# A change to a kernel

A Trainium2 kernel in raw Bass. Each change is traced through the code before it is run; then its result is given, and at the end why.

## The inputs

From the reference program:

~~~python
D_MODEL = 1024
BATCH = 1
SEQ = 128
DEPTH = 2
DEC_BATCH = 1
DEC_SEQ = 256
PAST_LEN = 128
GRID_W = 64
CHUNK = 128
EPS = 1e-6
A_GROUPS = 8
A_GROUP_DIM = 64
A_WIDTH = A_GROUPS * A_GROUP_DIM
B_HEADS = 8
B_QK_DIM = 64
B_V_DIM = 2 * B_QK_DIM
B_QK_WIDTH = B_HEADS * 2 * B_QK_DIM
B_WIDTH = B_HEADS * B_V_DIM
ROPE_THETA = 10000.0
ROPE_AXIS_DIM = B_QK_DIM // 2
ROPE_FREQS = ROPE_AXIS_DIM // 2
C_GROUPS = 4
C_GROUP_DIM = 128
C_WIDTH = C_GROUPS * C_GROUP_DIM
N_BRANCHES = 3
SPLIT_SIZES = (A_WIDTH, A_WIDTH, B_QK_WIDTH, B_QK_WIDTH, B_WIDTH, C_WIDTH, N_BRANCHES * D_MODEL)
IN_COLS = A_WIDTH * 2 + B_QK_WIDTH * 2 + B_WIDTH + C_WIDTH + N_BRANCHES * D_MODEL
N_EXPERTS = 16
N_EXPERT_GROUPS = 4
EXPERTS_PER_GROUP = N_EXPERTS // N_EXPERT_GROUPS
TOP_K = 2
D_EXPERT = 512
kernel_name = "hybrid_flow_prefix_diffattn_gmlp_fnet_moe"
_drawn_inputs = setup_inputs
def setup_inputs(seed: int = 0) -> dict:
    key = jax.random.key(seed)
    ks = iter(jax.random.split(key, 40))
    f32 = jnp.float32
    def nrm(shape, scale=1.0):
        return jax.random.normal(next(ks), shape, f32) * scale
    D = D_MODEL
    return {
        'x_prompt': nrm((BATCH, SEQ, D)),
        'x_sample': nrm((DEC_BATCH, DEC_SEQ, D)),
        'cache_k': nrm((DEC_BATCH, DEPTH, PAST_LEN, B_HEADS, 2 * B_QK_DIM)),
        'cache_v': nrm((DEC_BATCH, DEPTH, PAST_LEN, B_HEADS, B_V_DIM)),
        'c': nrm((DEC_BATCH, D)),
        'c_ctx': nrm((D,)),
        'w_mod': nrm((DEPTH, D, 6 * D), 0.1 * D ** -0.5),
        'b_mod': nrm((DEPTH, 6 * D), 0.02),
        'norm1_w': 1.0 + nrm((DEPTH, D), 0.02),
        'norm2_w': 1.0 + nrm((DEPTH, D), 0.02),
        'w_in': nrm((DEPTH, D, IN_COLS), D ** -0.5),
        'a_norm_w': 1.0 + nrm((DEPTH, A_WIDTH), 0.02),
        'a_w_s': nrm((DEPTH, A_GROUPS, CHUNK, CHUNK), CHUNK ** -0.5),
        'a_b_s': 1.0 + nrm((DEPTH, A_GROUPS, CHUNK), 0.1),
        'q_norm_w': 1.0 + nrm((DEPTH, B_QK_DIM), 0.02),
        'k_norm_w': 1.0 + nrm((DEPTH, B_QK_DIM), 0.02),
        'lambda_qk': nrm((DEPTH, 4, B_QK_DIM), 0.1),
        'subln_w': 1.0 + nrm((DEPTH, B_V_DIM), 0.02),
        'w_br_a': nrm((DEPTH, A_WIDTH, D), A_WIDTH ** -0.5),
        'w_br_b': nrm((DEPTH, B_WIDTH, D), B_WIDTH ** -0.5),
        'w_br_c': nrm((DEPTH, C_WIDTH, D), C_WIDTH ** -0.5),
        'w_out': nrm((DEPTH, D, D), D ** -0.5),
        'router_w': nrm((D, N_EXPERTS), D ** -0.5),
        'router_b': nrm((N_EXPERTS,), 0.01),
        'w_e_gate': nrm((DEPTH, N_EXPERTS, D, D_EXPERT), D ** -0.5),
        'w_e_up': nrm((DEPTH, N_EXPERTS, D, D_EXPERT), D ** -0.5),
        'w_e_down': nrm((DEPTH, N_EXPERTS, D_EXPERT, D), D_EXPERT ** -0.5),
    }
def setup_inputs(seed=0):
    import zlib
    import numpy as np
    out = dict(_drawn_inputs(seed))
    spreads = {}
    factors = {'cache_k': 3.346,
     'cache_v': 2.938,
     'norm1_w': 2.834,
     'norm2_w': 8.0,
     'a_norm_w': 8.0,
     'a_b_s': 8.0,
     'q_norm_w': 8.0,
     'k_norm_w': 2.8,
     'lambda_qk': 8.0,
     'subln_w': 8.0,
     'router_b': 6.254}
    for name, (base, spread) in spreads.items():
        noise = np.random.default_rng([zlib.crc32(name.encode()), seed]).standard_normal(out[name].shape)
        drawn = base * np.exp(spread * noise) if base else spread * noise
        out[name] = __import__('jax').numpy.asarray(drawn.astype(out[name].dtype))
    for name, factor in factors.items():
        out[name] = (out[name] * factor).astype(out[name].dtype)
    return out
~~~

## The kernel

This version passes the check below. Parts that the changes do not touch are left out, as marked.

~~~python
import math
import concourse.bass as bass
from concourse import mybir
F32 = mybir.dt.float32
F32R = mybir.dt.float32r
I32 = mybir.dt.int32
ACT = mybir.ActivationFunctionType
ALU = mybir.AluOpType
AX = mybir.AxisListType
P = 128
DEPTH = 2
D = 1024
NT = 3
T = NT * P
KD = D // P
W = 512
# ... lines 17 to 21 left out
NE = 16
EG = 4
RAW = 6
RING = 3
RING_MOE = 6
# ... lines 27 to 33 left out
W_IN_ORDER = [2, 3, 8, 4, 5, 1, 0, 6, 7]
BRANCHES = [("a", 0, 4), ("c", 2, 4), ("b", 1, 8)]
PAIRS_W_IN = 4 * len(W_IN_ORDER)
PAIRS_BR = sum(2 * (4 + s // 2) for _, _, s in BRANCHES)
# ... lines 38 to 44 stand in the diff
        USES.append(("gate", _g, _h, 4))
        USES.append(("br", _name, _h, _s // 2))
USES += [("gate", BRANCHES[2][1], h, 4) for h in range(2)]
USES += [("br", "b", h, 4) for h in range(2)]
# ... lines 49 to 53 left out
def lay_stream():
# ... lines 55 to 57 left out
    def add_pairs(names):
        for name in names:
            chunks.append(("pair", len(low)))
# ... lines 61 to 77 left out
CHUNKS, LOW, _DENSE, _MOE = lay_stream()
DENSE0, DENSE_CHUNK0 = [p for p, _ in _DENSE], [c for _, c in _DENSE]
MOE0, MOE_CHUNK0 = [p for p, _ in _MOE], [c for _, c in _MOE]
# ... lines 81 to 113 left out
R_MERGED = R_YB + HEADS
R_NORM2 = R_MERGED + KD
R_LOGITS = R_NORM2 + KD
R_BACK = R_LOGITS + 1
# ... lines 118 to 124 stand in the diff
    full_even=KD, full_odd=KD, hT_hi=2 * KD, hT_ready=2 * KD,
    aux_ready=AUX_ROUNDS, aux_free=AUX_ROUNDS,
    in_evac=N_IN, gate_evac=3 * 6, br_evac=3 * 6, out_evac=2,
    v_sumsq=1, v_meansq=1, v_root=1, vn_done=1, ya_tok=1, ya_hi=4, ya_ready=4,
# ... lines 129 to 137 left out
    pick_ready=NE, idx_acc=NE, idx_ready=NE, pickT_ready=NE, X_acc=NE + 1, xe_hi=NE + 1, xe_ready=NE + 1,
    gathered0=16 * NE // 2, gathered1=16 * NE // 2, silu_done=NE,
    a_done=NE, eT_acc=NE, eT_hi=NE, eT_ready=NE, out_hi=NE, out_ready=NE,
# ... lines 141 to 149 left out
def build(nc, io):
    sems = {}
    def sem(name):
        if name not in sems:
            sems[name] = nc.alloc_semaphore(name)
        return sems[name]
    def at(name, l, k):
        return l * PER[name] + CREDIT.get(name, 0) + k
    top = [(nc.sbuf_base + 63) // 64 * 64]
    def place(name, shape, dt, offset=None):
# ... lines 160 to 169 left out
    raw = place("raw", [P, RAW, 2, W], F32)
# ... lines 171 to 177 left out
    wxh = place("wxh", [P, RING_MOE, 2, W], F32R, wh_at)
    wxl = place("wxl", [P, RING_MOE, 2, W], F32R, wl_at)
# ... lines 180 to 222 left out
    xeT = place("xeT", [P, 2, 2, KD, P], F32R, r_ya + 8192)
    xeT1 = place("xeT1", [P, 2, KD, P], F32R, r_uv)
    eaT = place("eaT", [P, 2, 4, P], F32R, r_uv + 8192)
# ... lines 226 to 231 left out
    oes = [place("oe_even", [P, 2, D], F32R, r_ya), place("oe_odd", [P, 2, D], F32R, r_z)]
    oe = oes[0]
    sg = place("sg", [P, W], F32, r_kc)
    ae = place("ae", [P, W], F32, r_kc + 2048)
# ... lines 236 to 244 left out
    slot_gate = place("slot_gate", [P, 4], F32)
# ... lines 246 to 278 left out
    ps = nc.alloc_psum_tensor("ps", [P, 8, W], F32)
# ... lines 280 to 284 left out
    w_eg = io["w_e_gate"].rearrange("l e k n -> (l e k) n")
    w_eu = io["w_e_up"].rearrange("l e k n -> (l e k) n")
    w_ed = io["w_e_down"].rearrange("l e k n -> (l e k) n")
# ... lines 288 to 313 left out
    def is_expert(e, n):
        return isinstance(e, int) and e == n
    landed = [sem(f"chunk_landed{i}") for i in range(RAW)]
    def landed_at(c):
        return 16 * (c // RAW + 1)
    def released(c):
        kind, which = CHUNKS[c]
        return dict([LOW[which]]) if kind == "pair" else {"mod_used": MOD_COUNT[which]}
    def use_end(l, u):
        return DENSE0[l] + sum(use[3] for use in USES[:u + 1])
    CHUNKS_EXPERT = PAIRS_EXPERT
    def used_at(l, e, q):
        return e * PAIRS_EXPERT + (MOE0[l] + q + 1)
    def lo_at(l, e, q):
        if q < 0:
            q, e = q + PAIRS_EXPERT, e - 1
        name, value = LOW[MOE0[l] + q]
        per = sum(1 for i in range(PAIRS_EXPERT) if (i in POOL_Q) == (name == "lo_pool"))
        return name, e * per + value
    def expert_chunk(l, e, j):
        c = MOE_CHUNK0[l] + j
        return c % RAW, e * (16 * (CHUNKS_EXPERT // RAW)) + landed_at(c)
    def sync_program(sp):
        def split(l, e, j):
            name, value = lo_at(l, e, j)
            sp.wait_ge(sem(name), value)
# ... lines 340 to 349 left out
        def small_loads(l):
# ... lines 351 to 358 left out
            for dst, src in rows:
                sp.dma_start(dst, src).then_inc(sem("small_in"), 16)
            for dst, src in ((dft_lat, io["t_dft_lat"]), (dft_pr, io["t_dft_pr"]), (dft_ch, io["t_dft_ch"])):
                sp.dma_start(dst[tuple([slice(None)] * len(dst.shape))], src).then_inc(sem("dft_in"), 16)
        for n in MOD_FRONT:
            for half in range(2):
                if MOD_CHUNK[0, n, half] == RAW:
                    for t in range(NT):
                        src = io["x_prompt"][0, :, :] if t == 0 else io["x_sample"][0, (t - 1) * P:t * P, :]
                        sp.dma_start(x[:, t, :], src).then_inc(sem("x_in"), 16)
                load_mod(0, n, half)
        for l in range(DEPTH):
            p = DENSE0[l]
            for kind, which, half, pairs in USES:
                for k in range(pairs):
                    c = PAIR_CHUNK[p]
                    if kind == "in":
                        load(c, w_in, l * D + 2 * P * k, which * W)
                    elif kind == "gate":
                        load(c, w_in, l * D + 2 * P * k, IN_COLS - 3 * D + which * D + half * W)
                    elif kind == "br":
                        load(c, w_br[which], l * pairs * 2 * P + 2 * P * k, half * W)
                    else:
                        load(c, w_out, l * D + 2 * P * k, half * W)
                    p += 1
                    if p == DENSE0[l] + RAW:
                        if l == 0:
                            for dst, src in const_loads():
                                sp.dma_start(dst, src).then_inc(sem("const_in"), 16)
                        else:
                            sp.wait_ge(sem("x_ready"), at("x_ready", l, 0))
                        small_loads(l)
            for b in beside_router(l):
# ... lines 392 to 412 stand in the diff
                    sp.wait_ge(sem(f"over_dve{l}"), over_at("dve", e, b, OVER_DVE["pick"] if i == 0 else OVER_DVE[f"c{i - 1}"]))
                    src = (w_eg, w_eg, w_eu, w_eu, w_ed, w_ed)[i]
                    row = (l * NE + e) * (D if i < 4 else W) + (i % 2 * W if i < 4 else 0)
                    col = 0 if i < 4 else (i % 2) * W
                    sp.dma_start(raw[:, 0:2, :, :].rearrange("p c k n -> p (c k) n"), src[bass.ds(row, 4 * P), col:col + W].rearrange("(k p) n -> p k n", p=P)
                                 ).then_inc(sem(f"over_dma{l}"), 16)
            second_pass(sp, l, turn)
        for t in range(NT):
            sp.wait_ge(sem("x_ready"), at("x_ready", DEPTH - 1, t + 1))
            dst = io["y_prompt"][0, :, :] if t == 0 else io["y_sample"][0, (t - 1) * P:t * P, :]
            sp.dma_start(dst, x[:, t, :]).then_inc(sem("y_out"), 16)
        sp.wait_ge(sem("y_out"), 16 * NT)
    def tensor_program(pe):
        T3 = ((0, 0), (0, 1), (1, 0))
        def mm3(out, act_hl, w_hl, start, stop):
            for n, (i, j) in enumerate(T3):
                ins = pe.matmul(out, act_hl[i], w_hl[j], start=start and n == 0, stop=stop and n == 2)
            return ins
        def wait_pair(p):
            pe.wait_ge(sem(LOW[p][0]), LOW[p][1])
        def transpose(out, in_, **kw):
            n = in_.shape[0]
            return pe.transpose(out, in_, ident[0:n, 0:n])
# ... lines 436 to 438 left out
        def mod_part(l, n, half, bank):
            if in_own_buffer(l, n, half):
                slot, count = own_slot(l, n, half)
                pe.wait_ge(sem(f"own_landed{slot}"), 16 * count)
                w = own[slot]
            else:
                c = MOD_CHUNK[l, n, half]
                for i in range(2):
                    pe.wait_ge(landed[(c + i) % RAW], landed_at(c + i))
# ... lines 448 to 466 left out
        def gates_before(l, n, g):
            return 2 * GATE_BLOCKS.index((l, n)) + g
# ... lines 469 to 480 left out
        def block_gate(blocks, n, g, bank=2):
            i = [m for _, m in blocks].index(n)
            l = blocks[i][0]
            pe.wait_ge(sem("gate_done"), gates_before(l, n, g))
            spread_gate(l, n, i % 2, bank, g)
# ... lines 486 to 496 left out
        for l in range(DEPTH):
# ... lines 498 to 567 left out
                        last.then_inc(sem("pair_used"), 1)
# ... lines 569 to 584 left out
                    last.then_inc(sem("pair_used"), 1)
# ... lines 586 to 592 left out
                pe.sem_inc(sem("pair_used"), 2)
# ... lines 594 to 630 left out
                    pe.wait_ge(sem("gate_done"), gates_before(l, 4, 1))
                    spread_gate(l, 5, 1, 0, 1)
                elif p == 67:
                    pe.wait_ge(sem("gate_done"), gates_before(l, 5, 2))
# ... lines 635 to 778 left out
            blocks = beside_router(l)
            more = l + 1 < DEPTH
# ... lines 781 to 868 left out
            def token_sums(e, k, out):
                pe.wait_ge(sem("pick_ready"), at("pick_ready", l, 1) + e)
                for t in range(NT):
                    last = pe.matmul(out, pick[:, k % 2, t, :], tokens_r[:, t, :], start=t == 0, stop=t == NT - 1)
                last.then_inc(sem("idx_acc"), 1)
            def rows_landed(e, k):
                pe.wait_ge(sem(f"gathered{k % 2}"), (e - k % 2) * 8 + at(f"gathered{k % 2}", l, 16))
            def turn_rows(k, half, bank):
                for i in range(4):
                    last = transpose(ps[:, bank, i * P:(i + 1) * P], xg[:, k % 2, half * W + i * P:half * W + (i + 1) * P])
                return last
            def combine(count, c, parts):
                t, half = c // 2, c % 2
                if not (isinstance(count, int) and count < 2):
                    pe.wait_ge(sem("comb_done"), at("comb_done", l, -1) + count)
                for n, odd in enumerate(parts):
                    for s in range(2):
# ... lines 886 to 942 stand in the diff
            if more:
                part(11, 0)
                block_gate(blocks, 10, 1)
            pe.wait_ge(sem("slot_done"), at("slot_done", l, 1))
            rows_landed(0, 0)
            for half in range(2):
                turn_rows(0, half, 3 + half).then_inc(sem("X_acc"), 1)
            if more:
                part(11, 1)
                pe.wait_ge(sem("gate_done"), gates_before(l, 11, 0))
            else:
# ... lines 954 to 964 stand in the diff
                def wait_dve(k):
                    pe.wait_ge(over_dve, over_at("dve", e, b, k))
                def chunk(i):
                    wait_dve(OVER_DVE[f"c{i}"])
                    for k in range(4):
                        s = (xeT1 if i < 4 else eaT)
                        j = k + (4 * (i % 2) if i < 4 else 0)
                        last = mm3(ps[:, (2, 2, 3, 3, 4, 5)[i], :], (s[:, 0, j, :], s[:, 1, j, :]),
# ... lines 973 to 991 left out
                for c in range(6):
                    wait_dve(OVER_DVE["out_lo"] if c < 2 else OVER_DVE["part"] + c - 2)
# ... lines 994 to 998 left out
    def scalar_program(act):
        chain = Chain(act, "act_chain")
        link = chain.link
        def hi(p):
            c = PAIR_CHUNK[p]
            act.wait_ge(landed[c % RAW], landed_at(c))
            if p >= RING:
                act.wait_ge(sem("pair_used"), p - RING + 1)
            act.activation(wh[:, p % RING, :, :], raw[:, c % RAW, :, :], ACT.Copy
                           ).then_inc(sem("hi_done"), 1)
# ... lines 1009 to 1026 left out
        def gate_row(l, n, bank, g):
            act.wait_ge(sem("gate_acc"), 2 * GATE_BLOCKS.index((l, n)) + g + 1)
            act.activation(gbc[:, n // 10, g, (n % 2) * W:(n % 2 + 1) * W], ps[:, bank, :], ACT.Copy
                           ).then_inc(sem("gate_done"), 1)
# ... lines 1031 to 1047 left out
        for dst, src in first_loads():
# ... lines 1049 to 1057 left out
        for l in range(DEPTH):
# ... lines 1059 to 1098 left out
            def norm_full(which, r0, k):
# ... lines 1100 to 1103 left out
                for g, c in ((0, slice(0, P)), (1, slice(P, T))):
                    ins = act.activation(full[:, 1, c], ps[:, 6 + (r0 + k) % 2, c], ACT.Identity,
                                         scale=scl[:, which, k, g:g + 1], bias=shf[:, which, k, g:g + 1])
# ... lines 1107 to 1120 left out
            def evac(u):
                kind, which, half, _ = USES[u]
                act.wait_ge(sem("pair_used"), use_end(l, u))
                base = bank_of(u)
                src = ps[:, base:base + NT, :]
# ... lines 1126 to 1257 left out
            def exps(h, i):
                t = (1, 0, 2)[i]
                act.wait_ge(sem("score_max"), at("score_max", l, 3 * h + max(i, 1) + 1))
                for m in range(MAPS):
                    if t == 0:
                        out, src = e0[h % 2][:, m, :], ps[:, 4 + m, T:4 * P]
                    else:
                        out, src = e12[h % 2][:, t - 1, m, :], ps[:, (4 if t == 1 else 6) + m, 0:T]
# ... lines 1266 to 1288 left out
                    act.wait_ge(sem("pair_used"), use_end(l, AFTER - 1))
# ... lines 1290 to 1349 left out
            blocks = beside_router(l)
            more = l + 1 < DEPTH
# ... lines 1352 to 1366 left out
            act.activation(logT[:, :], ps[0:2 * NE, 4, 0:T], ACT.Copy).then_inc(sem("logit_copied"), 1)
# ... lines 1368 to 1377 left out
            for i in range(2 * NT):
# ... lines 1379 to 1383 left out
                if half:
                    act.wait_ge(sem("aux_free"), at("aux_free", l, r + 1))
                    act.dma_start(h2_rows[t * P:(t + 1) * P, 0:D], h2[:, t, :]).then_inc(sem("h2_out"), 16)
                if not more and i == 3:
                    gate_row(l, 10, 2, 1)
            act.wait_ge(sem("gate_ready"), at("gate_ready", l, 1))
            act.dma_start(h2_rows[:, D:ROW].rearrange("(t p) e -> p t e", p=P), gate[:, :, :]).then_inc(sem("h2_out"), 16)
            if more:
                block_row(blocks, 10)
                gate_row(l, 10, 2, 0)
            else:
                gate_row(l, 11, 2, 0)
                gate_row(l, 11, 2, 1)
            def expert_hi(e, q):
                place, value = expert_chunk(l, e, q)
                act.wait_ge(landed[place], value)
                if isinstance(e, int) and e == 0 and q < RING:
                    act.wait_ge(sem("pair_used"), MOE0[l] - (MOE0[l] - 1 - q) % RING)
                elif not (isinstance(e, int) and e == 0 and q < RING_MOE):
# ... lines 1403 to 1433 stand in the diff
            for half in range(2):
                act.wait_ge(sem("X_acc"), at("X_acc", l, 1 + half))
                act.activation(xeT[:, 0, 0, 4 * half:4 * half + 4, :], ps[:, 3 + half, :].rearrange("p (k n) -> p k n", k=4), ACT.Copy
                               ).then_inc(sem("xe_hi"), 1)
# ... lines 1438 to 1445 stand in the diff
                def wait_pe(k):
                    act.wait_ge(sem(f"over_pe{l}"), over_at("pe", e, b, k))
                def chunk(i):
                    act.wait_ge(sem(f"over_dma{l}"), over_at("dma", e, b, 16 * (i + 1)))
                    wait_pe(OVER_PE["gathered"] if i == 0 else OVER_PE[f"c{i - 1}"])
                    act.activation(wh[:, 0:2, :, :], raw[:, 0:2, :, :], ACT.Copy
                                   ).then_inc(over_act, 1)
                wait_pe(OVER_PE["gathered"])
                act.activation(xeT1[:, 0, :, :], ps[:, 0:2, :].rearrange("p b (k n) -> p (b k) n", k=4), ACT.Copy
# ... lines 1455 to 1458 left out
                act.activation(sg[:, :], ps[:, 2, :], ACT.Silu).then_inc(over_act, 1)
# ... lines 1460 to 1469 left out
    def gpsimd_program(pool):
        def low_parts(first, end):
            for p in range(first, end):
                if LOW[p][0] == "lo_pool":
                    pool.wait_ge(sem("hi_done"), p + 1)
                    pool.tensor_tensor(wl[:, p % RING, :, :], raw[:, PAIR_CHUNK[p] % RAW, :, :],
                                       wh[:, p % RING, :, :].bitcast(F32), ALU.subtract).then_inc(sem("lo_pool"), 1)
        pool.memset(cs[:, :, :], 0.0).then_inc(sem("cs_zero"), 1)
        for l in range(DEPTH):
            low_parts(DENSE0[l], MOE0[l])
            last_row = pool.to_reg(T - 1)
            def fetch_rows(e, k):
                pool.wait_ge(sem("idx_ready"), at("idx_ready", l, 1) + e)
# ... lines 1483 to 1500 stand in the diff
        dve.sem_inc(sem("x_ready"), 1)
        def columns(l, i):
            if i == 0:
                dve.wait_ge(sem("col_acc"), COL_BLOCKS.index((l, 3)) + 1)
                link(dve.tensor_copy(scol[:, :], ps[:, 5, 64:64 + 57]))
                dve.tensor_scalar(subc[:, :], scol[:, 24:25], laminit[:, l, 1:2], None, ALU.mult)
# ... lines 1507 to 1509 left out
            def by_group(first):
                return scol[:, first:first + KD].unsqueeze(2).to_broadcast([P, KD, 2])
            dve.tensor_tensor(shf[:, i, :, :], mc[:, 0, :, :], by_group(25 + 16 * i), ALU.add)
            link(dve.scalar_tensor_tensor(scl[:, i, :, :], mc[:, 1, :, :], 1.0, by_group(33 + 16 * i), ALU.add, ALU.add))
            dve.tensor_tensor(scl[:, i, :, :], scl[:, i, :, :], by_group(8 * i), ALU.mult).then_inc(sem("col_ready"), 1)
            dve.wait_ge(sem("col_ready"), at("col_ready", l, 1 + i))
        for l in range(DEPTH):
# ... lines 1517 to 1527 left out
            def tile_rows(n):
# ... lines 1529 to 1531 left out
                dve.tensor_scalar(xn[:, t, :], x[:, t, :], st[:, 9 + t:10 + t], None, ALU.mult).then_inc(sem("xn_done"), 1)
# ... lines 1533 to 1596 left out
            def turned(s):
# ... lines 1598 to 1601 left out
                for t in range(NT):
# ... lines 1603 to 1611 left out
                    else:
                        for j in range(2):
                            src = v.rearrange("p h (a j c) -> p h a j c", j=2, c=16)[:, :, :, 1 - j, :]
# ... lines 1615 to 1695 left out
                dve.wait_ge(sem("pair_used"), use_end(l, BR_USES[n]))
# ... lines 1697 to 1709 left out
            def maxima(h):
                for t in (1, 0, 2):
                    if t != 0:
                        dve.wait_ge(sem("score_acc"), at("score_acc", l, 2 * h + t))
                    if t == 0:
                        src = ps[:, 4:6, T:4 * P]
                    else:
                        b = 4 if t == 1 else 6
                        src = ps[:, b:b + 2, 0:T]
# ... lines 1719 to 1790 left out
            dve.wait_ge(sem("pair_used"), use_end(l, len(USES) - 2))
# ... lines 1792 to 1811 left out
            rank, pair, grank, wgt, den = rt[:, 4, 0:48], rt[:, 5, 0:12], rt[:, 5, 16:28], rt[:, 6, 0:48], rt[:, 7, 0:6]
# ... lines 1813 to 1832 left out
            dve.tensor_tensor(m48.rearrange("p (g i) -> p g i", i=EG), selv.rearrange("p (g i) -> p g i", i=EG),
                              grank.unsqueeze(2).to_broadcast([P, 12, EG]), ALU.mult).then_inc(sem("mask_done"), 1)
# ... lines 1835 to 1838 left out
            dve.tensor_tensor(gate[:, :, :], wgt.rearrange("p (t e) -> p t e", t=NT),
                              den[:, 3:6].unsqueeze(2).to_broadcast([P, NT, NE]), ALU.mult).then_inc(sem("gate_ready"), 1)
# ... lines 1841 to 1848 left out
            def expert_lo(e, q):
                if q % PAIRS_EXPERT in POOL_Q:
                    return
                dve.wait_ge(sem("hi_done"), used_at(l, e, q))
                dve.tensor_tensor(wxl[:, q % RING_MOE, :, :], raw[:, expert_chunk(l, 0, q)[0], :, :],
                                  wxh[:, q % RING_MOE, :, :].bitcast(F32), ALU.subtract).then_inc(sem("lo_dve"), 1)
            def make_pick(e, k):
                for t in range(NT):
                    ins = dve.tensor_scalar(pick[:, k % 2, t, :], iota[:, 0:P], slot[:, t, bass.ds(e, 1)], None, ALU.is_equal)
                ins.then_inc(sem("pick_ready"), 1)
            def slot_rows(e, k, out):
                dve.wait_ge(sem("idx_acc"), at("idx_acc", l, 1) + e)
                dve.tensor_scalar(slot_index[:, k % 4:k % 4 + 1], out, float(NO_TOKEN), None, ALU.add)
                dve.tensor_scalar(slot_token[:, k % 4:k % 4 + 1], out, float(NO_TOKEN), None, ALU.add).then_inc(sem("idx_ready"), 1)
            def turned_pick(e, k):
                dve.tensor_scalar(pickT[:, k % 2, :, :].rearrange("p t n -> p (t n)"), iota[:, :], slot_token[:, k:k + 1], None,
                                  ALU.is_equal).then_inc(sem("pickT_ready"), 1)
            def own_gate(e, k):
                dve.tensor_copy(slot_gate[:, k % 4:k % 4 + 1], xg[:, k % 2, bass.ds(e + D, 1)])
            def combine(count, c, write=False):
                t, half = c // 2, c % 2
                dst = y[:, t, half * W:(half + 1) * W]
                dve.wait_ge(sem("comb_acc"), at("comb_acc", l, 1) + count)
                if write:
# ... lines 1873 to 1922 stand in the diff
            make_pick(0, 0)
# ... lines 1924 to 1929 stand in the diff
            for half in range(2):
                dve.wait_ge(sem("xe_hi"), at("xe_hi", l, 1 + half))
                if half == 0:
                    own_gate(0, 0)
                s = slice(4 * half, 4 * half + 4)
# ... lines 1935 to 1943 stand in the diff
                def wait_act(k):
                    dve.wait_ge(sem(f"over_act{l}"), over_at("act", e, b, k))
                def wait_pe(k):
                    dve.wait_ge(sem(f"over_pe{l}"), over_at("pe", e, b, k))
                def chunk(i):
                    wait_act(OVER_ACT[f"c{i}"])
                    dve.tensor_tensor(wl[:, 0:2, :, :], raw[:, 0:2, :, :],
                                      wh[:, 0:2, :, :].bitcast(F32), ALU.subtract
                                      ).then_inc(over_dve, 1)
                dve.tensor_scalar(cnt[:, 2:5], slot[:, :, bass.ds(e, 1)].rearrange("p t a -> p (t a)"),
                                  float(-P * b), None, ALU.add).then_inc(sem(f"over_col{l}"), 1)
                dve.tensor_copy(cnt[:, 5:8], gate[:, :, bass.ds(e, 1)].rearrange("p t a -> p (t a)")
# ... lines 1956 to 1961 left out
                dve.tensor_tensor(xeT1[:, 1, :, :], ps[:, 0:2, :].rearrange("p b (k n) -> p (b k) n", k=4),
                                  xeT1[:, 0, :, :].bitcast(F32), ALU.subtract).then_inc(over_dve, 1)
# ... lines 1964 to 1969 left out
                dve.tensor_tensor(ae[:, :], ps[:, 3, :], sg[:, :], ALU.mult).then_inc(over_dve, 1)
                wait_act(OVER_ACT["a_hi"])
                dve.tensor_tensor(eaT[:, 1, :, :], ps[:, 7, :].rearrange("p (k n) -> p k n", k=4),
                                  eaT[:, 0, :, :].bitcast(F32), ALU.subtract).then_inc(over_dve, 1)
                chunk(4)
                chunk(5)
                wait_act(OVER_ACT["out_hi"])
# ... lines 1977 to 2057 left out
def kernel(**inputs):
# ... lines 2059 to 2066 left out
    for name, a in arrays.items():
        io[name] = nc.dram_tensor(name, a.shape, F32, kind="ExternalInput").ap()
    for name, shape in _OUTS:
        io[name] = nc.dram_tensor(name, shape, F32, kind="ExternalOutput").ap()
# ... lines 2071 to 2073 left out
~~~

## The check

Each version is built for the chip and then run in the instruction-level simulator with its race detector on. The run must end, and the outputs must be finite and agree with the reference within bounds. A version can fail by a data race, a semaphore race, a deadlock, NaN or inf, wrong values, a read of memory that it has not written, or a refusal by the build. The simulator fills memory that was never written with NaN and refuses most reads of bytes that still belong to an earlier tile.

## Change 1, to the kernel above

~~~diff
--- before.py
+++ after.py
@@ -38,7 +38,8 @@
 PAIRS_OUT = 8
 PAIRS_DENSE = PAIRS_W_IN + PAIRS_BR + PAIRS_OUT
 PAIRS_EXPERT = 12
-POOL_Q = (3, 9)
+POOL_Q = ()
+HEAD = 8
 USES = [("in", b, 0, 4) for b in W_IN_ORDER]
 for _name, _g, _s in BRANCHES[:2]:
     for _h in range(2):
@@ -118,7 +119,7 @@
 AUX_ROUNDS = R_BACK + 2 * NT
 ROW = D + NE
 NO_TOKEN = 2 * T
-COMBINED = 6 * (NE // 2 + 1)
+COMBINED = 6 * (NE // 2)
 PER = dict(
     col_ready=2,
     x_half=NT, sumhalf=NT, out_tile=NT, sumsq=2 * NT, meansq=2 * NT, root=2 * NT, xn_done=2 * NT,
@@ -392,21 +393,30 @@
                 for part in range(2):
                     if not in_own_buffer(*b, part):
                         load_mod(*b, part)
+            def load_pair(e, q, src, row, col):
+                place = expert_chunk(l, 0, q)[0]
+                sp.dma_start(raw[:, place, :, :],
+                             src[bass.ds(row, 2 * P), col:col + W].rearrange("(k p) n -> p k n", p=P)
+                             ).then_inc(landed[place], 16)
+            def load_up(e, i, q):
+                load_pair(e, q, (w_eg, w_eu)[i // 4], (l * NE + e) * D + i % 4 * 2 * P, 0)
+            def load_down(e, i, q):
+                load_pair(e, q, w_ed, (l * NE + e) * W + i % 2 * 2 * P, i // 2 * W)
+            for i in range(HEAD):
+                if i < RAW:
+                    for name, value in released(MOE_CHUNK0[l] + i - RAW).items():
+                        sp.wait_ge(sem(name), value)
+                else:
+                    split(l, 0, i - RAW)
+                load_up(0, i, i)
             def expert(e, k):
-                for j in range(CHUNKS_EXPERT):
-                    place = expert_chunk(l, 0, j)[0]
-                    if is_expert(e, 0) and j < RAW:
-                        for name, value in released(MOE_CHUNK0[l] + j - RAW).items():
-                            sp.wait_ge(sem(name), value)
+                last = is_expert(e, NE - 1)
+                for j in range(4 if last else PAIRS_EXPERT):
+                    split(l, e, HEAD + j - RAW)
+                    if last or j >= 8:
+                        load_down(e, j % 4 if last else j - 8, HEAD + j)
                     else:
-                        split(l, e, j - RAW)
-                    if j < 8:
-                        src, row, col = (w_eg, w_eu)[j // 4], (l * NE + e) * D + j % 4 * 2 * P, 0
-                    else:
-                        src, row, col = w_ed, (l * NE + e) * W + j % 2 * 2 * P, (j - 8) // 2 * W
-                    sp.dma_start(raw[:, place, :, :],
-                                 src[bass.ds(row, 2 * P), col:col + W].rearrange("(k p) n -> p k n", p=P)
-                                 ).then_inc(landed[place], 16)
+                        load_up(e + 1, j, HEAD + j)
             expert_loop(sp, expert)
             def turn(e, b):
                 for i in range(6):
@@ -886,57 +896,76 @@
                         last = pe.matmul(ps[:, 6 + c % 2, :], pickT[:, odd, t, :], oes[odd][:, s, half * W:(half + 1) * W],
                                          start=n == 0 and s == 0, stop=n == len(parts) - 1 and s == 1)
                 last.then_inc(sem("comb_acc"), 1)
+            def up_pair(e, q, k, i):
+                name, value = lo_at(l, e, q)
+                pe.wait_ge(sem(name), value)
+                for n in range(2):
+                    j = 2 * (i % 4) + n
+                    last = mm3(ps[:, 2 + i // 4, :], (xeT[:, k % 2, 0, j, :], xeT[:, k % 2, 1, j, :]),
+                               (wxh[:, q % RING_MOE, n, :], wxl[:, q % RING_MOE, n, :]), start=j == 0, stop=j == KD - 1)
+                last.then_inc(sem("pair_used"), 1)
+            def down_pair(e, q, i):
+                name, value = lo_at(l, e, q)
+                pe.wait_ge(sem(name), value)
+                for n in range(2):
+                    j = 2 * (i % 2) + n
+                    last = mm3(ps[:, 4 + i // 2, :], (eaT[:, 0, j, :], eaT[:, 1, j, :]),
+                               (wxh[:, q % RING_MOE, n, :], wxl[:, q % RING_MOE, n, :]), start=j == 0, stop=j == 3)
+                last.then_inc(sem("pair_used"), 1)
+            def turn_act(count):
+                pe.wait_ge(sem("a_done"), at("a_done", l, 1) + count)
+                for j in range(4):
+                    last = transpose(ps[:, 0, j * P:(j + 1) * P], ae[:, j * P:(j + 1) * P])
+                last.then_inc(sem("eT_acc"), 1)
+            def head():
+                for i in range(HEAD):
+                    if i < 4 and i % 2 == 0:
+                        pe.wait_ge(sem("xe_ready"), at("xe_ready", l, 1 + i // 2))
+                    up_pair(0, i, 0, i)
+                    if i == 1:
+                        token_sums(2, 2, ps[:, 0, 0:2])
+                    if more and i in (2, 4):
+                        block_gate(blocks, 11, i // 4, 7)
+                    if i == 5:
+                        pe.wait_ge(sem("idx_ready"), at("idx_ready", l, 3))
+                        rows_landed(1, 1)
+                        turn_rows(1, 0, 0)
+                        turn_rows(1, 1, 1).then_inc(sem("X_acc"), 1)
+                pe.wait_ge(sem("gate_done"), gates_before(l, 11, 2))
             def expert(e, k):
-                first, last_one = is_expert(e, 0), is_expert(e, NE - 1)
-                ends = isinstance(e, int) and e >= NE - 2
-                start = isinstance(e, int) and e < 2
-                if not first:
-                    pe.wait_ge(sem("xe_ready"), at("xe_ready", l, 2) + e)
-                for q in range(8):
-                    if first and q < 4 and q % 2 == 0:
-                        pe.wait_ge(sem("xe_ready"), at("xe_ready", l, 1 + q // 2))
-                    name, value = lo_at(l, e, q)
-                    pe.wait_ge(sem(name), value)
-                    for i in range(2):
-                        j = 2 * (q % 4) + i
-                        last = mm3(ps[:, 2 + q // 4, :], (xeT[:, k % 2, 0, j, :], xeT[:, k % 2, 1, j, :]),
-                                   (wxh[:, q % RING_MOE, i, :], wxl[:, q % RING_MOE, i, :]), start=j == 0, stop=j == KD - 1)
-                    last.then_inc(sem("pair_used"), 1)
-                    if first and more and q in (2, 4):
-                        block_gate(blocks, 11, q // 4, 7)
-                    if q == (3 if first else 1) and not ends:
-                        token_sums(e + 2, k, ps[:, 0, 0:2])
-                    if q >= 2 and k % 2 == 0 and not start:
-                        if q == 2:
-                            pe.wait_ge(sem("out_ready"), at("out_ready", l, 0) + e)
-                            pe.wait_ge(sem("pickT_ready"), at("pickT_ready", l, 0) + e)
-                        combine(e * 3 + (q - 2 - 6), q - 2, (0, 1))
-                    if q >= 2 and last_one:
-                        if q == 2:
-                            pe.wait_ge(sem("out_ready"), at("out_ready", l, NE - 1))
-                            pe.wait_ge(sem("pickT_ready"), at("pickT_ready", l, NE - 1))
-                        combine(3 * NE - 6 + q - 2, q - 2, (0,))
-                    if q == 6 and first:
-                        pe.wait_ge(sem("gate_done"), gates_before(l, 11, 2))
-                    if q == 6 and not last_one:
-                        if not ends:
-                            pe.wait_ge(sem("idx_ready"), at("idx_ready", l, 3) + e)
-                        rows_landed(e + 1, k + 1)
-                        turn_rows(k + 1, 0, 0)
-                        turn_rows(k + 1, 1, 1).then_inc(sem("X_acc"), 1)
-                pe.wait_ge(sem("a_done"), at("a_done", l, 1) + e)
-                for j in range(4):
-                    last = transpose(ps[:, 4, j * P:(j + 1) * P], ae[:, j * P:(j + 1) * P])
-                last.then_inc(sem("eT_acc"), 1)
+                last = is_expert(e, NE - 1)
+                pairs = k % 2 == 0 and not is_expert(e, 0)
+                late = isinstance(e, int)
+                if not last:
+                    pe.wait_ge(sem("xe_ready"), at("xe_ready", l, 3) + e)
+                    pe.wait_ge(sem("silu_done"), at("silu_done", l, 1) + e)
+                    for i in range(8):
+                        up_pair(e, HEAD + i, k + 1, i)
+                        if i == 0:
+                            turn_act(e)
+                        if i == 1 and not (late and e + 3 >= NE):
+                            token_sums(e + 3, k + 3, ps[:, 1, 0:2])
+                        if i == 5 and not (late and e + 2 >= NE):
+                            pe.wait_ge(sem("eT_ready"), at("eT_ready", l, 1) + e)
+                            if not (late and e + 3 >= NE):
+                                pe.wait_ge(sem("idx_ready"), at("idx_ready", l, 4) + e)
+                            rows_landed(e + 2, k + 2)
+                            turn_rows(k + 2, 0, 0)
+                            turn_rows(k + 2, 1, 1).then_inc(sem("X_acc"), 1)
+                        if i >= 3 and pairs:
+                            if i == 3:
+                                pe.wait_ge(sem("out_ready"), at("out_ready", l, 0) + e)
+                                pe.wait_ge(sem("pickT_ready"), at("pickT_ready", l, 0) + e)
+                            combine(e * 3 + (i - 3 - 6), i - 3, (0, 1))
                 pe.wait_ge(sem("eT_ready"), at("eT_ready", l, 1) + e)
-                for q in range(8, PAIRS_EXPERT):
-                    name, value = lo_at(l, e, q)
-                    pe.wait_ge(sem(name), value)
-                    for i in range(2):
-                        j = 2 * (q % 2) + i
-                        last = mm3(ps[:, 4 + (q - 8) // 2, :], (eaT[:, 0, j, :], eaT[:, 1, j, :]),
-                                   (wxh[:, q % RING_MOE, i, :], wxl[:, q % RING_MOE, i, :]), start=j == 0, stop=j == 3)
-                    last.then_inc(sem("pair_used"), 1)
+                if not is_expert(e, 0):
+                    pe.wait_ge(sem("out_ready"), at("out_ready", l, 0) + e)
+                for i in range(4):
+                    down_pair(e, HEAD + i + (0 if last else 8), i)
+                    if i == 0 and pairs and not last:
+                        combine(e * 3 + (5 - 6), 5, (0, 1))
+                    if i == 1 and is_expert(e, NE - 2):
+                        turn_act(NE - 1)
             pe.wait_ge(sem("aux_free"), at("aux_free", l, AUX_ROUNDS))
             token_sums(0, 0, ps[:, 6, 0:2])
             token_sums(1, 1, ps[:, 7, 0:2])
@@ -954,11 +983,12 @@
                 pe.wait_ge(sem("gate_done"), gates_before(l, 11, 2))
             if l + 1 < DEPTH:
                 pe.wait_ge(sem("col_ready"), at("col_ready", l + 1, 1))
+            head()
             expert_loop(pe, expert)
             pe.wait_ge(sem("out_ready"), at("out_ready", l, NE))
             pe.wait_ge(sem("pickT_ready"), at("pickT_ready", l, NE))
             for c in range(6):
-                combine(3 * NE + c, c, (1,))
+                combine(3 * NE - 6 + c, c, (0, 1))
             def turn(e, b):
                 over_dve = sem(f"over_dve{l}")
                 over_pe = sem(f"over_pe{l}")
@@ -1403,31 +1433,41 @@
                     act.wait_ge(sem("pair_used"), used_at(l, e, q - RING_MOE))
                 act.activation(wxh[:, q % RING_MOE, :, :], raw[:, place, :, :], ACT.Copy
                                ).then_inc(sem("hi_done"), 1)
+            def gate_part(count, pair):
+                act.wait_ge(sem("pair_used"), pair)
+                act.activation(sg[:, :], ps[:, 2, :], ACT.Silu).then_inc(sem("silu_done"), 1)
+            def rows_hi(count, k):
+                act.wait_ge(sem("X_acc"), count)
+                act.activation(xeT[:, k % 2, 0, :, :], ps[:, 0:2, :].rearrange("p b (k n) -> p (b k) n", n=P), ACT.Copy
+                               ).then_inc(sem("xe_hi"), 1)
+            def act_hi(count):
+                act.wait_ge(sem("eT_acc"), at("eT_acc", l, 1) + count)
+                act.activation(eaT[:, 0, :, :], ps[:, 0, :].rearrange("p (k n) -> p k n", k=4), ACT.Copy
+                               ).then_inc(sem("eT_hi"), 1)
+            def out_hi(k, pair):
+                act.wait_ge(sem("pair_used"), pair)
+                act.activation(oes[k % 2][:, 0, :].rearrange("p (b n) -> p b n", b=2), ps[:, 4:6, :], ACT.Identity,
+                               scale=slot_gate[:, k % 4:k % 4 + 1]).then_inc(sem("out_hi"), 1)
             def expert(e, k):
-                first, last_one = is_expert(e, 0), is_expert(e, NE - 1)
-                for q in range(4, 9):
+                late = isinstance(e, int)
+                if not is_expert(e, 0):
+                    out_hi(k + 3, used_at(l, e, HEAD - 1))
+                if is_expert(e, NE - 1):
+                    out_hi(k, used_at(l, e, HEAD + 3))
+                    return
+                expert_hi(e, 14)
+                act_hi(e)
+                for q in (15, 16, 17):
                     expert_hi(e, q)
-                    if first and more and q in (5, 6):
-                        gate_row(l, 11, 7, q - 5)
-                act.wait_ge(sem("pair_used"), used_at(l, e, 3))
-                act.activation(sg[:, :], ps[:, 2, :], ACT.Silu).then_inc(sem("silu_done"), 1)
-                expert_hi(e, 9)
-                if not last_one:
-                    act.wait_ge(sem("X_acc"), at("X_acc", l, 3) + e)
-                    act.activation(xeT[:, (k + 1) % 2, 0, :, :], ps[:, 0:2, :].rearrange("p b (k n) -> p (b k) n", n=P), ACT.Copy
-                                   ).then_inc(sem("xe_hi"), 1)
-                for q in range(10, 12 if last_one else 13):
+                gate_part(e, used_at(l, e, HEAD + 3))
+                expert_hi(e, 18)
+                expert_hi(e, 19)
+                if not (late and e + 2 >= NE):
+                    rows_hi(at("X_acc", l, 4) + e, k + 2)
+                for q in range(20, 24 if is_expert(e, NE - 2) else 26):
                     expert_hi(e, q)
-                act.wait_ge(sem("eT_acc"), at("eT_acc", l, 1) + e)
-                act.activation(eaT[:, 0, :, :], ps[:, 4, :].rearrange("p (k n) -> p k n", k=4), ACT.Copy
-                               ).then_inc(sem("eT_hi"), 1)
-                if not last_one:
-                    for q in range(13, 16):
-                        expert_hi(e, q)
-                act.wait_ge(sem("xe_ready"), at("xe_ready", l, 2) + e)
-                act.wait_ge(sem("pair_used"), used_at(l, e, PAIRS_EXPERT - 1))
-                act.activation(oes[k % 2][:, 0, :].rearrange("p (b n) -> p b n", b=2), ps[:, 4:6, :], ACT.Identity,
-                               scale=slot_gate[:, k:k + 1]).then_inc(sem("out_hi"), 1)
+                if is_expert(e, NE - 2):
+                    act_hi(NE - 1)
             expert_hi(0, 0)
             if more:
                 gate_row(l, 10, 2, 1)
@@ -1438,8 +1478,15 @@
             expert_hi(0, 1)
             if more:
                 block_row(blocks, 11)
-            expert_hi(0, 2)
-            expert_hi(0, 3)
+            for q in range(2, 9):
+                expert_hi(0, q)
+                if more and q in (5, 6):
+                    gate_row(l, 11, 7, q - 5)
+            gate_part(0, used_at(l, 0, 3))
+            expert_hi(0, 9)
+            rows_hi(at("X_acc", l, 3), 1)
+            for q in range(10, 14):
+                expert_hi(0, q)
             expert_loop(act, expert)
             def turn(e, b):
                 over_act = sem(f"over_act{l}")
@@ -1483,18 +1530,9 @@
                 pool.indirect_dma_start(xg[:, k % 2, :], None, h2_rows[:, :],
                                         bass.IndirectOffsetOnAxis(ap=slot_index[:, k % 4:k % 4 + 1], axis=0),
                                         bounds_check=last_row, oob_is_err=False).then_inc(sem(f"gathered{k % 2}"), 16)
-            def expert(e, k):
-                for q in POOL_Q:
-                    pool.wait_ge(sem("hi_done"), used_at(l, e, q))
-                    pool.tensor_tensor(wxl[:, q % RING_MOE, :, :], raw[:, expert_chunk(l, 0, q)[0], :, :],
-                                       wxh[:, q % RING_MOE, :, :].bitcast(F32), ALU.subtract).then_inc(sem("lo_pool"), 1)
-                    if q == POOL_Q[0] and e < NE - 2:
-                        fetch_rows(e + 2, k + 2)
             pool.wait_ge(sem("h2_out"), at("h2_out", l, 16 * (NT + 1)))
-            fetch_rows(0, 0)
-            fetch_rows(1, 1)
             for e in range(NE):
-                expert(e, e % 4)
+                fetch_rows(e, e)
     def vector_program(dve):
         chain = Chain(dve, "dve_chain")
         link = chain.link
@@ -1873,50 +1911,65 @@
                     dve.tensor_copy(dst, ps[:, 6 + c % 2, :]).then_inc(sem("comb_done"), 1)
                 else:
                     dve.tensor_tensor(dst, ps[:, 6 + c % 2, :], dst, ALU.add).then_inc(sem("comb_done"), 1)
+            def rows_lo(e, k, count):
+                dve.wait_ge(sem("xe_hi"), count)
+                own_gate(e, k)
+                dve.tensor_tensor(xeT[:, k % 2, 1, :, :], ps[:, 0:2, :].rearrange("p b (k n) -> p (b k) n", n=P),
+                                  xeT[:, k % 2, 0, :, :].bitcast(F32), ALU.subtract).then_inc(sem("xe_ready"), 1)
+            def gated(count, pair):
+                dve.wait_ge(sem("silu_done"), at("silu_done", l, 1) + count)
+                dve.wait_ge(sem("pair_used"), pair)
+                dve.tensor_tensor(ae[:, :], ps[:, 3, :], sg[:, :], ALU.mult).then_inc(sem("a_done"), 1)
+            def act_lo(count):
+                dve.wait_ge(sem("eT_hi"), at("eT_hi", l, 1) + count)
+                dve.tensor_tensor(eaT[:, 1, :, :], ps[:, 0, :].rearrange("p (k n) -> p k n", k=4),
+                                  eaT[:, 0, :, :].bitcast(F32), ALU.subtract).then_inc(sem("eT_ready"), 1)
+            def out_lo(count, k):
+                dve.wait_ge(sem("out_hi"), at("out_hi", l, 1) + count)
+                dve.scalar_tensor_tensor(oes[k % 2][:, 1, :].rearrange("p (b n) -> p b n", b=2), ps[:, 4:6, :],
+                                         slot_gate[:, k % 4:k % 4 + 1],
+                                         oes[k % 2][:, 0, :].bitcast(F32).rearrange("p (b n) -> p b n", b=2),
+                                         ALU.mult, ALU.subtract).then_inc(sem("out_ready"), 1)
             def expert(e, k):
-                first, last_one = is_expert(e, 0), is_expert(e, NE - 1)
-                ends = isinstance(e, int) and e >= NE - 2
-                start = isinstance(e, int) and e < 2
-                if not ends:
-                    make_pick(e + 2, k)
-                expert_lo(e, 3)
-                expert_lo(e, 4)
-                if not ends:
-                    slot_rows(e + 2, k + 2, ps[:, 0, 0:1])
+                late = isinstance(e, int)
+                more_picks = not (late and e + 3 >= NE)
+                if not is_expert(e, 0):
+                    out_lo(e - 1, k + 3)
+                if is_expert(e, NE - 1):
+                    turned_pick(e, k)
+                    out_lo(e, k)
+                    return
                 if is_expert(e, 2):
                     dve.wait_ge(sem("gate_acc"), 2 * (GATE_BLOCKS.index((l, 11)) + 1))
                     if l + 1 < DEPTH:
                         dve.wait_ge(sem("col_acc"), COL_BLOCKS.index((l + 1, 3)) + 1)
                 def added(c):
-                    if k % 2 == 0 and not start:
+                    if k % 2 == 0 and not is_expert(e, 0):
                         combine(e * 3 + (c - 6), c, write=is_expert(e, 2))
-                    elif last_one:
-                        combine(3 * NE - 6 + c, c)
-                for c in range(5):
-                    expert_lo(e, 5 + c)
+                if more_picks:
+                    make_pick(e + 3, k + 3)
+                expert_lo(e, 14)
+                act_lo(e)
+                expert_lo(e, 15)
+                if more_picks:
+                    slot_rows(e + 3, k + 3, ps[:, 1, 0:1])
+                expert_lo(e, 16)
+                for c in range(3):
+                    expert_lo(e, 17 + c)
                     added(c)
-                dve.wait_ge(sem("silu_done"), at("silu_done", l, 1) + e)
-                dve.wait_ge(sem("pair_used"), used_at(l, e, 7))
-                dve.tensor_tensor(ae[:, :], ps[:, 3, :], sg[:, :], ALU.mult).then_inc(sem("a_done"), 1)
+                if not (late and e + 2 >= NE):
+                    rows_lo(e + 2, k + 2, at("xe_hi", l, 4) + e)
+                added(3)
+                expert_lo(e, 20)
+                added(4)
+                gated(e + 1, used_at(l, e, HEAD + 7))
+                expert_lo(e, 21)
                 added(5)
-                if not last_one:
-                    dve.wait_ge(sem("xe_hi"), at("xe_hi", l, 3) + e)
-                    own_gate(e + 1, k + 1)
-                    dve.tensor_tensor(xeT[:, (k + 1) % 2, 1, :, :], ps[:, 0:2, :].rearrange("p b (k n) -> p (b k) n", n=P),
-                                      xeT[:, (k + 1) % 2, 0, :, :].bitcast(F32), ALU.subtract).then_inc(sem("xe_ready"), 1)
-                expert_lo(e, 10)
-                dve.wait_ge(sem("eT_hi"), at("eT_hi", l, 1) + e)
-                dve.tensor_tensor(eaT[:, 1, :, :], ps[:, 4, :].rearrange("p (k n) -> p k n", k=4),
-                                  eaT[:, 0, :, :].bitcast(F32), ALU.subtract).then_inc(sem("eT_ready"), 1)
-                expert_lo(e, 11)
                 turned_pick(e, k)
-                if not last_one:
-                    for q in range(12, 15):
-                        expert_lo(e, q)
-                dve.wait_ge(sem("out_hi"), at("out_hi", l, 1) + e)
-                dve.scalar_tensor_tensor(oes[k % 2][:, 1, :].rearrange("p (b n) -> p b n", b=2), ps[:, 4:6, :], slot_gate[:, k:k + 1],
-                                         oes[k % 2][:, 0, :].bitcast(F32).rearrange("p (b n) -> p b n", b=2),
-                                         ALU.mult, ALU.subtract).then_inc(sem("out_ready"), 1)
+                for q in range(22, 24 if is_expert(e, NE - 2) else 26):
+                    expert_lo(e, q)
+                if is_expert(e, NE - 2):
+                    act_lo(NE - 1)
             dve.wait_ge(sem("flag_ready"), at("flag_ready", l, 1))
             dve.wait_ge(sem("slot_done"), at("slot_done", l, 1))
             dve.wait_ge(sem("iota_in"), 16 * (l + 1))
@@ -1924,6 +1977,7 @@
             make_pick(1, 1)
             slot_rows(0, 0, ps[:, 6, 0:1])
             slot_rows(1, 1, ps[:, 7, 0:1])
+            make_pick(2, 2)
             if l + 1 < DEPTH:
                 columns(l + 1, 0)
             expert_lo(0, 0)
@@ -1935,9 +1989,18 @@
                 dve.tensor_tensor(xeT[:, 0, 1, s, :], ps[:, 3 + half, :].rearrange("p (k n) -> p k n", k=4),
                                   xeT[:, 0, 0, s, :].bitcast(F32), ALU.subtract).then_inc(sem("xe_ready"), 1)
                 expert_lo(0, 1 + half)
+            expert_lo(0, 3)
+            expert_lo(0, 4)
+            slot_rows(2, 2, ps[:, 0, 0:1])
+            for q in range(5, 9):
+                expert_lo(0, q)
+            rows_lo(1, 1, at("xe_hi", l, 3))
+            gated(0, used_at(l, 0, 7))
+            for q in range(9, 14):
+                expert_lo(0, q)
             expert_loop(dve, expert)
             for c in range(6):
-                combine(3 * NE + c, c)
+                combine(3 * NE - 6 + c, c)
             dve.wait_ge(sem("comb_done"), at("comb_done", l, COMBINED))
             def turn(e, b):
                 over_dve = sem(f"over_dve{l}")
~~~

### Trace

1. Hunks, in order.
 - `POOL_Q = ()`, `HEAD = 8`: every expert low part moves to the vector queue.
 - `COMBINED` goes 54 → 48.
 - Sync: order becomes 8 up pairs of expert 0, then per expert 8 up pairs of e+1 and 4 down pairs of e (`raw`, `landed`).
 - Tensor: `head()` and a new `expert` (banks 0–7, `xeT`, `eaT`, `ae`, `oes`, `pickT`). The activation transpose moves from bank 4 to bank 0, and token sums reach 3 ahead.
 - Final combine starts at `3 * NE - 6` with parts `(0, 1)`.
 - Scalar: `gate_part`, `rows_hi`, `act_hi`, `out_hi`, with a prelude through pair 13.
 - Pool: only gathers, `fetch_rows(e, e)`.
 - Vector: the matching low parts, `make_pick(2, 2)` early, `slot_rows` 3 ahead.

2. Do the totals match `PER`?
 - `pair_used`: 8 + 15·12 + 4 = 192.
 - `hi_done` and the low parts: 14 + 14·12 + 10 = 192.
 - `X_acc`, `xe_hi`, `xe_ready`: 2 + 1 + 14 = 17 = NE+1.
 - `silu_done`, `a_done`, `eT_acc`, `out_hi`: 16 each.
 - `pick_ready`: 3 + 13 = 16.
 - Combines: experts 2, 4, …, 14 give 42, plus 6 gives 48 = `COMBINED`.

 All agree.

3. Is the weight stream read in the order loaded? Load `HEAD + j` carries up pair j of e+1 for j < 8 and down pair j−8 of e otherwise. The tensor queue takes `up_pair(e, HEAD + i, k + 1, i)` and `down_pair(e, HEAD + i + 8, i)`. At e = 15 both use 8..11, absolute 188..191. Slot reuse: `split(l, e, HEAD + j - RAW)` waits on the low part six pairs back, which itself follows the high part. Since 12 is a multiple of 6, slots repeat per expert. `lo_at` with q up to 19 indexes `LOW` past one expert; how that list is filled is left out.

4. Gathers lost `hi_done` as pacing. Can `fetch_rows(2)` overwrite `xg[:, 0]` too early? It waits `idx_ready` for expert 2. On the vector queue that increment follows both `xe_hi` waits (so both halves of `turn_rows(0)` are finished) and `own_gate(0, 0)`. For e+3, `slot_rows(e + 3)` follows `rows_lo(e + 1)` of the preceding trip, which waits `xe_hi`. The vector queue is strict FIFO, so `idx_ready` stands after the last reads.

5. Banks 0 and 1 in a middle trip, e = 5. `xe_ready` at 3 + e frees both from expert 6's rows. `turn_act(5)` fills bank 0 and `token_sums(8)` bank 1. Before `turn_rows` the queue waits `eT_ready` 1 + e and `idx_ready` 4 + e, so both readers are done. Bank 2 is covered by `silu_done` 1 + e. Bank 3 is covered by `a_done` inside `turn_act`, ahead of i = 4. Banks 4–5 are covered by `out_ready` e before the down pairs.

6. `token_sums(2, 2, ps[:, 0, 0:2])` in `head()` now comes after pair 1 instead of pair 3. Low part 1 needs `expert_hi(0, 1)`, which the scalar queue issues before `block_row(blocks, 11)`. If the row of block 11 lay in bank 0, this would be unordered. The bank used by `part` and `block_row` is left out, so this stays open.

7. Could the queues wait in a circle? In trip e, `expert_hi(e, 19)` needs pair 13 (i = 5), after which `X_acc` rises for `rows_hi`. Ahead of that, `act_lo(e)` and `slot_rows(e + 3)` stand early on the vector queue. `added(2)` needs combine 2 at i = 5. `added(4)` needs the combine at i = 7. `added(5)` needs the one after down pair 0, whose low part 16 is already done. No circle appears.

8. `oes` and `pickT`: `out_hi` of expert e runs in trip e+1 after `used_at(l, e + 1, 7)`, i.e. pair 19 of trip e. Combine 5 precedes that in tensor order. `turned_pick(e, k)` follows `added(5)`. Both reuses are ordered.

9. `eaT` has shape `[P, 2, 4, P]`: one buffer. Is each rewrite after the preceding expert's last down pair? Middle trip: the down pairs of e−1 are (e, 4..7). `act_hi(e)` follows `expert_hi(e, 14)`, which waits `used_at(l, e, 8)`. It also waits `eT_acc`, raised after up pair (e, 8). Ordered.

10. Last rewrite, expert 15, in trip 14. The tensor loop runs `down_pair` 16 and 17. Then `if i == 1 and is_expert(e, NE - 2): turn_act(NE - 1)` raises `eT_acc` to its 16th value. Then `down_pair` 18 and 19 run. Those two read `eaT[:, 0, j, :]` and `eaT[:, 1, j, :]` for j = 0..3, still expert 14's activations.

11. What holds the scalar queue? In trip 14 it issues highs 20..23. High 23 waits `used_at(l, 14, 17)`, the pair just before the transpose. Then `act_hi(NE - 1)` waits only `eT_acc` 16 and writes `eaT[:, 0, :, :]`. No wait for pairs 18 or 19 stands before it; the next, `used_at(l, 15, HEAD - 1)`, is in trip 15, after the write.

12. Does anything delay the write indirectly? `a_done` 16 needs only pair 15 of trip 14. Low parts 18 and 19 come early on the vector queue, so they let the matmuls go on but do not order the write behind them. The vector side repeats the fault: `act_lo(NE - 1)` waits `eT_hi` 16 and writes `eaT[:, 1]`. The Trainium skill's architecture page says engines run in parallel and synchronize only through semaphores; none orders these accesses.

13. Weighing. The reads of `eaT` by `down_pair` 18 and 19 and its rewriting by `act_hi(15)` are unordered on every schedule, already in layer 0. The left-out lines in steps 3 and 6 could add to this but not cure it. No certain deadlock or build refusal showed. The race detector should report a race on `eaT`; values for expert 14's second output half could also be wrong.

Verdict before the run: it fails with a data race (chance of passing: 4 in 100).

### Result

The version failed with a data race.

~~~text
RaceCondition: Single-core race (core 0)
WRITE(eaT_104) without proper synchronization with prior op READ(eaT_104) which is PE instruction #3665, but this WRITE is only synchronized with PE instructions through #3663.
Prior Instruction I-6141 :  PE Matmult out=[dt.float32@ps_set+2560:[[4096, 128], [1, 512]]] in=[dt.float32r@wxl_56_set:[[6144, 128], [1, 512]], dt.float32r@eaT_104_set:[[1024, 128], [1, 128]]] start_tensor_calc=False stop_tensor_calc=False tile_size=(128, 128) tile_position=(0, 0) 
Current Instruction I-12420 : ACT Activation wait:S[eT_acc]>=16 out=[dt.float32r@eaT_104_set:[[1024, 128], [1, 512]]] in=[dt.float32@ps_set:[[4096, 128], [1, 512]], 0, 1, 0] func=ActivationFunctionType.Copy  update:S[eT_hi]++1
~~~

## Trying a fix

Steps 10 and 11 found this. The read of `eaT` is PE #3665, into bank 5 (`ps_set+2560`), so it belongs to `down_pair` 18; `eT_acc>=16` covers only #3663. The last `turn_act` must follow pair 19, which also orders the vector rewrite.

~~~diff
--- before.py
+++ after.py
@@ -965,5 +965,5 @@
                     if i == 0 and pairs and not last:
                         combine(e * 3 + (5 - 6), 5, (0, 1))
-                    if i == 1 and is_expert(e, NE - 2):
+                    if i == 3 and is_expert(e, NE - 2):
                         turn_act(NE - 1)
             pe.wait_ge(sem("aux_free"), at("aux_free", l, AUX_ROUNDS))
~~~

The 16th `eT_acc` now follows every down-pair read of expert 14, so `act_hi(NE - 1)` and, behind `eT_hi`, `act_lo(NE - 1)` are ordered. Counts and banks stay the same. Pairs 18 and 19 need only low parts that stand earlier on the vector queue, so no circle forms. What remains is a fault after this point that the stopped run hid, in the second pass or layer 1; the printed waits show none. Chance of passing: 87 in 100.

The patched version passed the check.

The run confirms that the race on `eaT` is gone and that no fault which it hid remains in the simulator; the patched version was not run on a chip. The patch cures the fault. It gives up the last transpose ahead of pairs 18 and 19. "The last `turn_act` must follow pair 19" is too strong: a scalar wait on `pair_used` for pair 19 before `act_hi(NE - 1)` is another place. Bank 5 alone does not single out `down_pair` 18, since pair 19 writes it too; the first block of `eaT` does.

## Why change 1 failed

The rule comes from the code and the Trainium skill's PSUM page: matmuls complete in program order, so an increment covers only what was issued before it. In the kernel before the change, every expert's transposes stood after the preceding expert's last down pair, so `eT_acc` covered the reads of the one buffer. On a chip the engines are ordered only by semaphores, so the write could corrupt expert 14's second output half (not run).

The trace in hindsight. The forecast was right, and by the real cause. Steps 10 and 11 decided it, and they hold. The totals recount: 8 + 15·12 + 4 = 192, 14 + 14·12 + 10 = 192, 3 + 13 = 16, 42 + 6 = 48. Steps 3 and 6 rested on left-out lines (how `LOW` is filled, the bank of `block_row`). The passing run shows no fault there in the simulator, and supports the finding of no circle in step 7. The vector half of the fault in step 12, `act_lo(NE - 1)`, was not named by the message; the patched version orders it through `eT_hi`.

To carry over. When a pipelined loop gets a special last trip that moves a producer ahead of the final readers of a single buffer, check that the semaphore released by the moved producer still comes after all those reads, and otherwise that another wait, direct or through other semaphores, puts the write after the last reader.
